# A change to a kernel

A Trainium2 kernel in raw Bass. Each change is traced through the code before it is run; then its result is given, and at the end why.

## The inputs

From the reference program:

~~~python
D_MODEL = 1024
BATCH = 1
SEQ = 256
DEPTH = 2
GRID_W = 64
CTX_LEN = 256
EPS = 1e-6
MLSTM_HEADS = 8
MLSTM_DQK = 64
MLSTM_DV = 64
MLSTM_CONV = 3
MLSTM_CHUNK = 64
DIFF_HEADS = 4
DIFF_DQK = 64
DIFF_DV = 128
ROPE_BASE = 10000.0
Q_BLOCK = 128
CONV_WIDTH = 31
D_FF = 2816
N_EXPERTS = 8
TOP_K = 2
D_FF_EXPERT = 2816
MOE_BLOCK = 128
MQK = MLSTM_HEADS * MLSTM_DQK
MV = MLSTM_HEADS * MLSTM_DV
MG = 4 * MLSTM_HEADS
DQK = DIFF_HEADS * 2 * DIFF_DQK
DVW = DIFF_HEADS * DIFF_DV
OFF_MQ = 0
OFF_MK = OFF_MQ + MQK
OFF_MV = OFF_MK + MQK
OFF_MO = OFF_MV + MV
OFF_MG = OFF_MO + MV
OFF_DQ = OFF_MG + MG
OFF_DK = OFF_DQ + DQK
OFF_DV = OFF_DK + DQK
IN0_WIDTH = OFF_DV + DVW
MIX0_WIDTH = MV + DVW
F32 = jnp.float32
HEAD_DIM = 64
DSA_HEADS = 4
DSA_TOPK = 256
IDX_HEADS = 8
IDX_DIM = 32
FOX_HEADS = 6
NSA_HEADS = 6
NSA_KV_GROUPS = 2
NSA_HPG = NSA_HEADS // NSA_KV_GROUPS
NSA_CMP_LEN = 32
NSA_CMP_STRIDE = 16
NSA_SEL_BLOCK = 64
NSA_SEL_N = 16
NSA_WINDOW = 512
NSA_Q_BLOCK = 64
def setup_inputs(seed=0):
    out = dict(first_inputs(seed))
    for name, value in second_inputs(seed + 1).items():
        if name != "x":
            out[name + "_2"] = value
    return out
def setup_inputs(seed=0):
    import zlib
    import numpy as np
    out = dict(_drawn_inputs(seed))
    spreads = {}
    factors = {'l0_mlstm_norm_g': 3.632,
     'l0_lambda_q2': 2.957,
     'l1_conv_pw1_b': 4.3,
     'l1_conv_dw_b': 3.715,
     'l1_conv_ln_b': 3.53,
     'l1_conv_pw2_b': 3.745,
     'l1_ffn_post_g': 4.037,
     'b_ada_2': 8.0,
     'cmp_pe_2': 8.0,
     'ln_g_2': 3.985,
     'ln_b_2': 3.884}
    for name, (base, spread) in spreads.items():
        noise = np.random.default_rng([zlib.crc32(name.encode()), seed]).standard_normal(out[name].shape)
        drawn = base * np.exp(spread * noise) if base else spread * noise
        out[name] = jnp.asarray(drawn.astype(out[name].dtype))
    for name, factor in factors.items():
        out[name] = (out[name] * factor).astype(out[name].dtype)
    return out
~~~

## The kernel

This version passes the check below. Parts that the changes do not touch are left out, as marked.

~~~python
from contextlib import ExitStack
import math
import numpy as np
import concourse.bass as bass
from concourse import mybir
F32 = mybir.dt.float32
ALU = mybir.AluOpType
ACT = mybir.ActivationFunctionType
AX = mybir.AxisListType.X
P = 128
D = 1024
KT = D // P
T = 256
C = 256
TT = T // P
# ... lines 16 to 20 left out
RING = 9
# ... lines 22 to 27 left out
NC = 15
TOPK = 64
CAP = 98
# ... lines 31 to 35 left out
FFN_CH = 3 * KT * FT // BLOCKS
# ... lines 37 to 48 left out
STREAM_CH = PRE_CH + NE * EXPERT_CH + LAYERS * L2_CH
def const_table():
    i = np.arange(P)
    r, c = i[:, None], i[None, :]
    t = {}
# ... lines 54 to 59 stand in the diff
            k = o % period
            if k < half:
                m[o + half, o] = -1.0
            else:
                m[o - half, o] = 1.0
# ... lines 65 to 68 left out
    tok = np.arange(T, dtype=np.float32)
    row, col = np.floor(tok / 64).astype(np.float32), (tok % 64).astype(np.float32)
    inv_ax = (np.float32(10000.0) ** (-np.arange(0, 32, 2, dtype=np.float32) / 32)).astype(np.float32)
# ... lines 72 to 75 left out
    for name, half in (("64", 32), ("32", 16)):
        inv = (np.float32(10000.0) ** (-np.arange(half, dtype=np.float32) / half)).astype(np.float32)
        ang = inv[i % half][:, None] * tok[None, :]
        t["cos" + name], t["sin" + name] = np.cos(ang), np.sin(ang)
    s = np.arange(T)[None, :]
    t["ncum"] = np.concatenate([-1.0 * (r + P * k <= s) for k in range(TT)], 1)
    cd = np.where(c > r, NEG, 0.0)
    t["cmask"] = np.concatenate([cd, np.zeros((P, P)), cd], 1)
    t["fmask"] = np.concatenate([np.where(c < r, NEG, 0.0)] * 2, 1)
    t["bmask"] = np.concatenate([np.where(c > r, NEG, 0.0)] * 2, 1)
    cend = 16 * np.arange(16)[None, :] + 31
    t["cmpmask"] = np.concatenate([np.where((cend <= r + P * k) & (np.arange(16)[None, :] < NC), 0.0, NEG)
                                   for k in range(TT)], 1)
    t["iota"] = np.broadcast_to(np.arange(CAP)[None, :], (P, CAP))
    return t
def offsets(widths):
    at, out = 0, {}
    for n, w in widths:
        out[n] = (at, w)
        at += w
# ... lines 96 to 102 stand in the diff
           ("mnorm", 4), ("lam", 4), ("dnorm", 4), ("fpre0", 8), ("fpost0", 8), ("mod_b1", 48), ("pre1", 8),
           ("post1", 8), ("pw1_b", 16), ("dw_w", 31 * 8), ("dw_b", 8), ("ln_g", 8), ("ln_b", 8), ("pw2_b", 8),
           ("fpre1", 8), ("fpost1", 8), ("router", 64), ("c2", 8)]
SMALL_AT, SMALL_N = offsets(SMALL_W)
LAYER_W = [("b_ada", 24), ("pe_k", 32), ("pe_v", 32), ("ln_g2", 8), ("ln_b2", 8), ("b_f", 6)]
LAYER_AT, LAYER_N = offsets(LAYER_W)
def interleave(n, m):
    main, side = [], []
    for k in range(n):
        main.append(k + len(side))
        while len(side) < (k + 1) * m // n:
            side.append(k + 1 + len(side))
    return main, side
class Stream:
    def __init__(self, nc, ring, dram, sems):
        self.nc, self.ring, self.dram, self.landed = nc, ring, dram, sems
        self.used = self.issued = 0
        self.total = 0
        self.base = 0
# ... lines 122 to 124 left out
    def chunk(self, g):
        return self.ring[:, (g % RING) * CH:(g % RING + 1) * CH]
    def wait(self, eng, g):
        eng.wait_ge(self.landed[g % RING], 16 * (g // RING + 1))
    def load(self, sp, first, n, freed):
        last = min(first + n + RING, self.total)
        for g in range(self.issued, last):
            old = g - RING
            if old >= first and old - first < n:
                sp.wait_ge(*freed[old - first])
            sp.dma_start(self.chunk(g), self.dram[self.base + g]).then_inc(self.landed[g % RING], 16)
        self.issued = max(self.issued, last)
# ... lines 137 to 141 left out
class Stage:
    def __init__(self, nc, name, sems):
        self.nc, self.name, self.names = nc, name, sems
    def __enter__(self):
        self.stack = ExitStack()
        self.sems = {n: self.stack.enter_context(self.nc.semaphore(f"{self.name}_{n}")) for n in self.names}
        self.inner = ExitStack()
        self.block = self.inner.enter_context(self.nc.Block())
        return self.block, [self.sems[n] for n in self.names]
    def __exit__(self, *a):
        self.inner.close()
        for s in self.sems.values():
            self.nc.gpsimd.sem_clear(s)
        self.nc.all_engine_barrier()
        self.stack.close()
class Chain:
    def __init__(self, eng, sem):
        self.eng, self.sem, self.n = eng, sem, 0
# ... lines 160 to 165 left out
    def sync(self):
        self.eng.wait_ge(self.sem, self.n)
def build(nc, a):
    ctx = ExitStack()
    with ctx:
# ... lines 171 to 191 left out
        PS = ctx.enter_context(nc.psum_tensor("PS", [P, 8, 512], F32))
        UX = U2[:, :, C:C + T]
        UC = U2[:, :, 0:C]
        def const(name):
            at, w = CONST_AT[name]
            return consts[:, at:at + w]
# ... lines 198 to 204 left out
        def area(at, n):
            return arena[:, at:at + n]
# ... lines 207 to 211 left out
        def norm(name, src, scale_of, finish, center=False, eps=EPS, prepare=None):
            sq = area(0, KT * T).rearrange("p (k t) -> p k t", k=KT)
            tmp = area(KT * T, KT * T).rearrange("p (k t) -> p k t", k=KT)
            with Stage(nc, name, ["chain", "sq_ready", "sum_ready", "centred", "var_ready", "std_ready", "scaled", "done"]) as (
                    block, (chain, sq_ready, sum_ready, centred, var_ready, std_ready, scaled, done)):
                def finishing(eng, who):
                    for k in range(KT):
                        if finish[0](k) == who:
                            eng.wait_ge(scaled, k + 1)
                            finish[1](eng, k, tmp[:, k, :]).then_inc(done, 1)
# ... lines 222 to 263 left out
        def plus_bias(dst, b, func=ACT.Identity):
            return (lambda k: "act",
                    lambda act, k, tmp: nc.scalar.activation(dst[:, k, :], tmp, func, bias=b[:, k:k + 1]))
        def modulated(name, src, dst, g, shift, scale):
            norm(name, src, lambda k: coef[:, k:k + 1], plus_bias(dst, shift),
                 prepare=lambda dve, link: link(dve.scalar_tensor_tensor(out=coef[:, 0:KT], in0=scale, scalar=1.0, in1=g,
                                                                         op0=ALU.add, op1=ALU.mult)))
        def residual(name, src, g, gate):
            norm(name, src, lambda k: coef[:, k:k + 1],
                 (lambda k: "pool" if k < 4 else "dve",
                  lambda eng, k, tmp: eng.tensor_tensor(XT[:, k, :], XT[:, k, :], tmp, ALU.add)),
                 prepare=lambda dve, link: link(dve.tensor_tensor(coef[:, 0:KT], gate, g, ALU.mult)))
        class Side:
            def __init__(self, places, parts, acc_at):
                self.places, self.parts = places, parts
                self.vec = [v for n, v, _o, _b in parts for _ in range(n)]
                self.acc = area(acc_at, 4 * 256).rearrange("p (b n) -> p b n", b=4)
            def sum_rows(self, dve, link, z, acc_ready, acc_used):
                ws.wait(dve, self.places[z])
                if z >= 4:
                    dve.wait_ge(acc_used, z - 3)
                w = ws.chunk(self.places[z]).rearrange("p (n k c) -> p n k c", n=2, k=KT)
# ... lines 286 to 293 left out
                ins.then_inc(acc_ready, 1)
            def sum_partitions(self, pe, z, acc_ready, acc_used):
                pe.wait_ge(acc_ready, z + 1)
# ... lines 297 to 299 left out
                ins.then_inc(acc_used, 1)
            def finish(self, dve, acc_used, side_done):
                dve.wait_ge(acc_used, len(self.places))
                at = 0
                for n, _v, out, bias in self.parts:
                    ps = PS[:, 7, 2 * at:2 * at + 2 * n]
                    ins = dve.tensor_copy(out, ps) if bias is None else dve.tensor_tensor(out, ps, bias, ALU.add)
# ... lines 307 to 315 stand in the diff
            n_side = sum(part[0] for part in side[0]) if side else 0
# ... lines 317 to 323 stand in the diff
                if t.matmuls:
                    fills.append(t)
# ... lines 326 to 339 stand in the diff
                def _(pe):
                    z = 0
                    for j, t in enumerate(fills):
                        if t.chunk is not None:
                            ws.wait(pe, first + main[t.chunk])
                        for need in t.needs:
                            wait_done(pe, need)
# ... lines 347 to 355 stand in the diff
                            z += 1
                    for z in range(z, n_side):
                        sd.sum_partitions(pe, z, acc_ready, acc_used)
                def evacuate(eng, who, link):
                    z = 0
                    for t in tasks:
                        if t.engine == who:
                            if t.serial and t.count > 1:
# ... lines 364 to 369 stand in the diff
                                    wait_done(eng, need)
                                t.evacuate(eng, None, link).then_inc(by[who], 1)
                        if who == "dve" and t.matmuls and t.chunk is not None and last[t.chunk] == t.fill and z < n_side:
                            sd.sum_rows(eng, link, z, acc_ready, acc_used)
                            z += 1
                    if who == "dve" and n_side:
                        for z in range(z, n_side):
                            sd.sum_rows(eng, link, z, acc_ready, acc_used)
                        sd.finish(eng, acc_used, side_done)
                @block.scalar
                def _(act):
                    evacuate(act, "act", Chain(act, chain_a))
                @block.vector
                def _(dve):
                    evacuate(dve, "dve", Chain(dve, chain_d))
        def tile_task(k, h, rhs, engine, evacuate, ncols=P, c0=0):
            def matmuls(bank, chunk):
                w = chunk.rearrange("p (n k c) -> p n k c", n=2, k=KT)
                N = rhs.shape[2]
                return [(bank[0:ncols, 0:N], w[:, h, kt, c0:c0 + ncols], rhs[:, kt, :], kt == 0, kt == KT - 1)
                        for kt in range(KT)]
            return Task(k, matmuls, engine, evacuate)
        def token_task(k, lhs, t0, engine, evacuate):
            def matmuls(bank, chunk):
                w = chunk.rearrange("p (n k c) -> p n k c", n=2, k=KT)
                o = bank[:, 0:2 * P].rearrange("p (n c) -> p n c", n=2)
                return [(o, lhs[:, kt, t0:t0 + P], w[:, :, kt, :], kt == 0, kt == KT - 1) for kt in range(KT)]
            return Task(k, matmuls, engine, evacuate)
        def copy_to(dst, n=None, scale=1.0):
            def f(act, bank, link):
                o = dst
                src = bank[0:dst.shape[0], 0:dst.shape[1]] if len(dst.shape) == 2 else \
                    bank[:, 0:dst.shape[1] * dst.shape[2]].rearrange("p (a b) -> p a b", a=dst.shape[1])
                return nc.scalar.activation(o, src, ACT.Copy, scale=scale)
            return f
        def copy_bias(dst, b):
            def f(act, bank, link):
                return nc.scalar.activation(dst, bank[:, 0:dst.shape[1]], ACT.Identity, bias=b)
            return f
        def pointwise(name, steps, prefetch=False):
            with Stage(nc, name, ["step_done"]) as (block, (step_done,)):
                def run(eng, who):
                    for i, (w, f) in enumerate(steps):
                        if w.rstrip("!") == who:
                            assert w == who or steps[i - 1][0].rstrip("!") == who
                            if i and w == who:
                                eng.wait_ge(step_done, i)
                            f(eng).then_inc(step_done, 1)
                    eng.nop()
# ... lines 419 to 441 left out
            def f(dve, bank, link):
                link.go(dve.tensor_tensor(tmp[:, 0, :], bank[:, 0:T], const(sin), ALU.mult))
                link(dve.tensor_tensor(tmp[:, 1, :], x, const(cos), ALU.mult))
                return dve.tensor_tensor(dst, tmp[:, 0, :], tmp[:, 1, :], ALU.add)
            return Task(None, lambda bank, chunk: [(bank[:, 0:T], const(rot), x, True, True)], "dve", f, (need,), serial=True)
        def ffn(name, src, side):
# ... lines 448 to 452 left out
            main, places = interleave(FFN_CH, n_side)
# ... lines 454 to 456 left out
            with Stage(nc, name, ["chain", "pair_ready", "silu_ready", "hidden_done", "w2_chunk", "y_ready", "y_done",
# ... lines 458 to 460 left out
                def _(sp):
                    own = [(pair_ready, m + 1) for m in range(FT)] + [(w2_chunk, q + 1) for q in range(n2 - 1)] + [(y_ready, KT)]
                    freed = dict(zip(main, own))
# ... lines 464 to 466 left out
                def _(pe):
                    for m in range(FT):
                        ws.wait(pe, first + main[m])
# ... lines 470 to 480 left out
                    for o in range(KT):
                        if o >= 3:
                            pe.wait_ge(y_done, o - 2)
                        for m in range(FT):
                            if b % BLOCKS == 0:
                                ws.wait(pe, first + main[FT + b // BLOCKS])
# ... lines 487 to 503 left out
                def _(act):
                    for m in range(FT):
# ... lines 506 to 508 left out
                        nc.scalar.activation(EX[:, m % 2, :], PS[:, m % 4, 0:T], ACT.Silu).then_inc(silu_ready, 1)
                    for o in range(KT):
                        act.wait_ge(y_ready, o + 1)
                        nc.scalar.activation(YT[:, o, :], PS[:, 4 + o % 3, 0:T], ACT.Copy).then_inc(y_done, 1)
# ... lines 513 to 525 left out
        def attention(name, jobs, scale, at):
# ... lines 527 to 555 left out
            with Stage(nc, name, ["chain", "scores", "negmax", "exps", "probs", "turned", "turned_copied", "out_ready", "out_done"]) as (
# ... lines 557 to 596 left out
                def _(dve):
                    link = Chain(dve, chain)
                    for i in range(n + 3):
# ... lines 600 to 609 left out
                        if q >= 0:
                            dve.wait_ge(exps, cum[q])
                            nb = len(jobs[q]["scores"])
# ... lines 613 to 646 left out
                def _(act):
                    for i in range(n + 3):
# ... lines 649 to 660 left out
                        if 0 <= q < n:
# ... lines 662 to 666 left out
                            while z < len(ps):
# ... lines 668 to 671 left out
                                rows, at_ = ps[z][3], ps[z][5]
# ... lines 673 to 677 left out
                        if 0 <= q < n and jobs[q].get("gate") is None:
                            act.wait_ge(out_ready, q + 1)
                            nc.scalar.activation(jobs[q]["out"], out_ps(q), ACT.Copy).then_inc(out_done, 1)
# ... lines 681 to 687 left out
        with Stage(nc, "head", ["small_in", "x_in", "ctx_in", "chain", "zeroed", "vec_ready", "sq_ready", "sum_ready", "var_ready", "std_ready",
# ... lines 689 to 695 left out
            def _(sp):
# ... lines 697 to 700 left out
                for g in range(MOD_FIRST):
                    sp.dma_start(ws.chunk(g), ws.dram[g]).then_inc(landed[g % RING], 16)
# ... lines 703 to 712 left out
            def _(act):
                act.wait_ge(small_in, 32)
                act.wait_ge(zeroed, 1)
                for v, name in enumerate(("c", "c_ctx")):
                    nc.scalar.activation(cs32[:, :, v], sm(name), ACT.Silu).then_inc(vec_ready, 1)
# ... lines 718 to 728 left out
                for k in range(MOD_FIRST):
                    for q in quarter:
                        act.wait_ge(q, k + 1)
                    nc.scalar.activation(part[:, k, :], PS[:, k % 4, 0:2 * P], ACT.Copy).then_inc(part_copied, 1)
# ... lines 733 to 810 left out
            def f(dve, bank, link):
                for z, (s0, d0) in enumerate(segs):
                    x, y = bank[:, s0:s0 + T], dst[:, d0:d0 + T]
                    link(dve.tensor_scalar(y, x, cw[:, 3 * col + 1:3 * col + 2], None, ALU.mult))
                    link(dve.scalar_tensor_tensor(out=y[:, 1:T], in0=x[:, 0:T - 1], scalar=cw[:, 3 * col:3 * col + 1],
                                                  in1=y[:, 1:T], op0=ALU.mult, op1=ALU.add))
                    ins = dve.scalar_tensor_tensor(out=y[:, 0:T - 1], in0=x[:, 1:T], scalar=cw[:, 3 * col + 2:3 * col + 3],
                                                   in1=y[:, 0:T - 1], op0=ALU.mult, op1=ALU.add)
                    if z < len(segs) - 1:
                        link(ins)
                return ins
# ... lines 822 to 841 left out
        def gate_step(engine, f):
            need = gate_steps[-1] if gate_steps else tasks[0]
            gate_steps.append(Task(None, None, engine, lambda e, b, link: f(e), (need,)))
        for engine, f in log_sigmoid_steps(lf, B8, M8):
# ... lines 846 to 870 left out
        for m in range(8):
            dst = dq[:, m, :] if m < 4 else dk[:, m - 4, :]
# ... lines 873 to 912 left out
        with Stage(nc, "mlstm", ["chain", "kq", "mrow", "e_done", "s_done", "num", "h_done"]) as (
# ... lines 914 to 967 left out
            def _(dve):
                link = Chain(dve, chain)
                for i in range(NH + 1):
                    if i < NH:
                        h = i
                        dve.wait_ge(kq, h + 1)
                        for d in range(2):
                            dve.wait_ge(e_done, 10 * h + 5 * d + 5)
                            sc = scores_of(h)
                            full, half, q0 = (2, 3, P) if d == 0 else (3, 2, 0)
# ... lines 978 to 1046 left out
        def out_proj(name, src, dst, bias=None):
# ... lines 1048 to 1067 left out
            def f(act, b, link):
                for w in range(w0, w1):
                    ins = nc.scalar.activation(DG[:, k - ND, w, :], ident, ACT.Copy, scale=dw[:, k, w:w + 1])
                    if w < w1 - 1:
                        link.go(ins)
                link.sync()
                return ins
            return Task(None, None, "act", f, ())
        def convolve_pair(k0):
            def f(dve, b, link):
                for w in range(W):
                    for k in (k0, k0 + 1):
                        x, y = hp[:, k, w:w + T], YT[:, k, :]
                        if w == 0:
                            ins = dve.tensor_scalar(y, x, dw[:, k, 0:1], sm("dw_b", k, 1), ALU.mult, ALU.add)
                        else:
                            dve.wait_ge(link.sem, link.n - 1)
                            ins = dve.scalar_tensor_tensor(out=y, in0=x, scalar=dw[:, k, w:w + 1], in1=y, op0=ALU.mult, op1=ALU.add)
                        if (w, k) != (W - 1, k0 + 1):
                            link.go(ins)
                link.sync()
                return ins
# ... lines 1090 to 1106 left out
            def matmuls(bank, chunk):
                return [(bank[:, 0:T], DG[:, k - ND, w, :], hp[:, k, w:w + T], w == 0, w == W - 1) for w in range(W)]
# ... lines 1109 to 1180 left out
        with Stage(nc, "uturn", ["turned", "copied"]) as (block, (turned, copied)):
            @block.tensor
            def _(pe):
                for j in range(4):
                    t, half = j // 2, j % 2
# ... lines 1186 to 1196 left out
        with Stage(nc, "experts", ["s1_built", "sg_built", "left_done", "right_done", "silu_ready", "hidden", "sg_turned", "pl_copied",
# ... lines 1198 to 1209 left out
            def _(sp):
                for g in range(ws.issued, min(last_ch + RING, ws.total)):
# ... lines 1212 to 1220 left out
                    sp.dma_start(ws.chunk(g), ws.dram[g]).then_inc(landed[g % RING], 16)
# ... lines 1222 to 1224 left out
            def _(pe):
                def hidden_tile(e, m, src, n):
                    w = ws.chunk(first + e * EXPERT_CH + m).rearrange("p (n k c) -> p n k c", n=2, k=KT)
                    for h in range(2):
                        for kt in range(KT):
                            for c, side_done, _y, _g in sides:
                                ins = pe.matmul(PS[c:c + 64, m % 4, h * T:h * T + n], w[:, h, kt, c:c + 64], src[:, kt, 0:n],
                                                start=(kt == 0), stop=(kt == KT - 1))
                                if h == 1 and kt == KT - 1:
                                    ins.then_inc(side_done, 1)
                def down(e, o, n):
                    for m in range(FT):
# ... lines 1237 to 1243 left out
                        for c, side_done, y_done, _g in sides:
# ... lines 1245 to 1248 left out
                            elif b % BLOCKS == BLOCKS - 1:
                                ins.then_inc(side_done, 1)
# ... lines 1251 to 1259 left out
                def turn(e, o):
# ... lines 1261 to 1263 left out
                    pe.transpose(PS[0:CAP, o % 2, 0:P], YF[:, o % 2, 0:CAP], ident).then_inc(turned, 1)
                def place(e, o):
# ... lines 1266 to 1270 left out
                    pe.matmul(PS[:, 2 + o % 2, 0:T], YC[0:CAP, o % 2, :], PL[0:CAP, :], start=True, stop=True).then_inc(placed, 1)
# ... lines 1272 to 1337 left out
            def _(act):
                def silus(e, n):
                    if e:
                        act.wait_ge(hidden, e * FT)
                    for m in range(FT):
# ... lines 1343 to 1346 left out
                        nc.scalar.activation(EX[:, m % 2, 0:n], PS[:, m % 4, 0:n], ACT.Silu).then_inc(silu_ready, 1)
                        if n == CAP and m == 5:
# ... lines 1349 to 1351 left out
                            nc.scalar.activation(PL[0:CAP, :], PS[0:CAP, 7, 0:T], ACT.Copy).then_inc(pl_copied, 1)
                def copy_gathered(e, b):
                    act.wait_ge(gathered_left, 2 * e + b + 1)
                    act.wait_ge(gathered_right, 2 * e + b + 1)
                    nc.scalar.activation(UCT[:, 4 * b:4 * b + 4, :], PS[:, 6 + b, 0:4 * CAP].rearrange("p (k c) -> p k c", k=4),
                                         ACT.Copy).then_inc(u_copied, 1)
                def within_capacity():
                    copy_gathered(0, 0)
                    copy_gathered(0, 1)
                    for e in range(NE):
                        silus(e, CAP)
                        for o in range(KT):
# ... lines 1364 to 1367 left out
                            nc.scalar.activation(YF[:, o % 2, 0:CAP], PS[:, 4 + o % 2, 0:CAP], ACT.Copy).then_inc(y_copied, 1)
# ... lines 1369 to 1372 left out
                def over():
                    for e in range(NE):
# ... lines 1375 to 1378 left out
                        nc.scalar.activation(GB[:, :], PS[:, 6, 0:T], ACT.Copy).then_inc(gb_copied, 1)
# ... lines 1380 to 1386 left out
            def _(dve):
                def one_hot(e, dst, val, built):
                    for t in range(2):
                        dve.tensor_scalar(dst[:, t, :], const("iota"), POS[:, t, e:e + 1], val[:, t, e:e + 1],
                                          ALU.is_equal, ALU.mult).then_inc(built, 1)
# ... lines 1392 to 1397 left out
                def within_capacity():
                    one_hot(0, S1, MK, s1_built)
                    one_hot(0, SG, GA, sg_built)
                    for e in range(NE):
# ... lines 1402 to 1411 left out
                        for o in range(KT):
# ... lines 1413 to 1415 left out
                            dve.tensor_copy(YC[0:CAP, o % 2, :], PS[0:CAP, o % 2, 0:P]).then_inc(yc_copied, 1)
# ... lines 1417 to 1442 left out
                dve.nop()
# ... lines 1444 to 1463 left out
        SCR2 = 12048
        for ly in range(LAYERS):
            def u_apply():
                st = [("dve", lambda e: e.tensor_copy(layer_small[:, :], all_small[:, ly * LAYER_N:(ly + 1) * LAYER_N])),
                      ("dve", lambda e: e.tensor_tensor(mod[:, 0:24], adac[:, ly * 24:(ly + 1) * 24], lsm("b_ada"), ALU.add)),
                      ("dve", lambda e: e.tensor_scalar(coef[:, 0:8], mod[:, 8:16], 1.0, None, ALU.add)),
                      ("dve", lambda e: e.tensor_scalar(coef[:, 8:16], mod[:, 16:24], 1.0, None, ALU.add))]
                for k in range(KT):
                    st.append(("dve!" if k else "dve", lambda e, k=k: e.tensor_scalar(UX[:, k, :], XT[:, k, :], coef[:, k:k + 1], mod[:, k:k + 1],
# ... lines 1473 to 1481 stand in the diff
            rtmp = area(SCR2 + 1928, 2 * T).rearrange("p (b t) -> p b t", b=2)
            ptmp = area(SCR2 + 2440, T)
            lt1, lt2 = (area(SCR2 + at_, 12).rearrange("p (t n) -> p t n", t=2) for at_ in (2696, 2712))
            SBC = area(SCR2 + 2728, 2 * 16).rearrange("p (j n) -> p j n", j=2)
            PBC = area(SCR2 + 2760, 3 * 16).rearrange("p (j n) -> p j n", j=3)
            PT = area(SCR2 + 2808, 2 * 640).rearrange("p (j n) -> p j n", j=2)
            SBW = [U2[:, 6:8, 0:C], area(SCR2 + 4088, 512).rearrange("p (b n) -> p b n", b=2)]
            TH = area(SCR2 + 4600, 2 * T).rearrange("p (j t) -> p j t", j=2)
# ... lines 1490 to 1493 left out
            def add(*args, **kw):
                tasks.append(Task(*args, **kw))
                return tasks[-1]
            def unit(name):
                u = L2_UNITS.index(name)
                return u // 2, u % 2
            def feature_tile(name, dst, func=ACT.Copy):
                k, h = unit(name)
                tasks.append(tile_task(k, h, UX, "act", lambda act, bank, link: nc.scalar.activation(dst, bank[:, 0:T], func)))
                return tasks[-1]
            def tokens(c_, t):
                tasks.append(token_task(unit(f"t{c_}")[0], UX, t * P, "act", copy_to(tokm[:, t, 256 * c_:256 * (c_ + 1)])))
                return tasks[-1]
            r32, r64 = ("rot32", "cos32", "sin32"), ("rot64", "cos64", "sin64")
            def roped(x, dst, r, need):
                tasks.append(rope_task(x, dst, rtmp, *r, need))
# ... lines 1510 to 1515 left out
                link(e.tensor_tensor(fz, fz, fb, ALU.add))
                return e.scalar_tensor_tensor(out=lt1, in0=fz, scalar=-1.0, in1=fz, op0=ALU.mult, op1=ALU.max)
            def build_blocks(z, half):
                def f(dve, b, link):
# ... lines 1520 to 1526 stand in the diff
                _t, at_, n_ = rows[t]
                b0 = 32 * (h % 4)
                def f(dve, bank, link):
                    o, w = isc[:, at_:at_ + n_], tokm[:, t, I_W + h:I_W + h + 1]
                    if h == 0:
                        return dve.tensor_scalar(o, bank[:, 0:n_], 0.0, w, ALU.max, ALU.mult)
                    link(dve.tensor_scalar(ptmp[:, 0:n_], bank[:, 0:n_], 0.0, w, ALU.max, ALU.mult))
# ... lines 1534 to 1548 stand in the diff
                def f(dve, b, link):
                    row = isc[:, at_:at_ + n_]
                    if step == 0:
                        link(dve.tensor_tensor(row, row, const("cmask")[:, at_:at_ + n_], ALU.add))
                    for r in range(2 * step, 2 * step + 2):
                        cur, nxt = (wk[:, (r - 1) % 2, 0:n_] if r else row), wk[:, r % 2, 0:n_]
                        link(dve.max(m8, cur))
                        ins = dve.match_replace(nxt, m8, cur, SEL)
                        if r % 2 == 0 or r == TOPK // 8 - 1:
                            link(ins)
                    if step == TOPK // 16 - 1:
# ... lines 1560 to 1566 stand in the diff
                    link.go(dve.tensor_tensor(foxb[:, h, 0:P], bank[:, 0:P], const("cmask")[:, 0:P], ALU.add))
                    return dve.tensor_tensor(foxb[:, h, P:3 * P], bank[:, 0:T], const("cmask")[:, P:3 * P], ALU.add)
                return add(None, lambda bank, chunk: [(bank[:, 0:T], fz[:, t, h:h + 1].broadcast_to([P, P]), ncum[:, t, :], t == 0, t == 1)
                                                      for t in range(2)], "dve", f, (need,))
            def second_k(bank, chunk):
                return [(bank[:, 0:NC], chunk[:, 8 * P:9 * P], hc[:, 0:NC], True, True)]
            def second_v(bank, chunk):
                return [(bank[0:NC, 0:P], hc[:, NC:2 * NC], chunk[:, 9 * P:10 * P], True, True)]
            def span(t):
                return slice(0, P) if t == 0 else slice(P, 3 * P)
            def keys(t):
                return slice(0, P * (t + 1))
            def vals(c0, t):
                return [tokm[:, s, c0:c0 + 64] for s in range(t + 1)]
            halves = [slice(0, 64), slice(64, P)]
            done = {}
            def softmax_scores(i, job):
# ... lines 1584 to 1592 left out
                def wide_matmuls(bank, chunk):
# ... lines 1594 to 1597 left out
                def one_matmul(b):
                    return lambda bank, chunk: [(bank[:, 0:w], *job["scores"][b], True, True)]
# ... lines 1600 to 1603 left out
                needs = job["needs"] + ((done["exp", i - 2],) if i >= 2 else ())
                if not wide:
                    add(None, one_matmul(0), "dve", lambda dve, bank, link: biased(dve, bank, 0, 1), needs, serial=True)
                    done["scores", i] = add(None, one_matmul(1), "dve", last_in, (), serial=True)
                else:
                    add(None, wide_matmuls, "dve", wide_in, needs, serial=True)
                if wide:
                    def short_matmuls(bank, chunk):
                        q_, k_ = job["scores"][0]
                        return [(bank[:, 0:NC], q_, k_, True, True)]
                    def short_in(dve, bank, link):
                        sb_ = SBC[:, i % 2, 0:NC]
# ... lines 1616 to 1622 left out
            def softmax_exp(i, job):
                S_ = ST[:, i % 3, :]
                def f(act, b, link):
                    n_ = len(job["scores"])
                    for bi in range(n_):
                        ins = nc.scalar.activation(buffer(PBW[i % 3], PBC[:, i % 3, :], job, bi), buffer(SBW[i % 2], SBC[:, i % 2, :], job, bi), ACT.Exp,
                                                   bias=S_[:, 4 + bi:5 + bi], scale=1.0, accum_out=S_[:, 8 + bi:9 + bi])
                        if bi < n_ - 1:
                            link.go(ins)
                    link.sync()
                    return ins
                needs = (done["scores", i],) + ((done["turned", i - 3],) if i >= 3 else ())
# ... lines 1635 to 1637 left out
                def f(dve, b, link):
                    n_ = len(job["scores"])
                    link(dve.tensor_scalar(S_[:, 8:8 + n_], S_[:, 8:8 + n_], 1e-30, None, ALU.max))
                    link(dve.reciprocal(S_[:, 12:12 + n_], S_[:, 8:8 + n_]))
                    if job["coef"] is not None:
                        link(dve.tensor_tensor(S_[:, 12:12 + n_], S_[:, 12:12 + n_], job["coef"], ALU.mult))
                    for bi in range(n_):
                        p_ = buffer(PBW[i % 3], PBC[:, i % 3, :], job, bi)
                        ins = dve.tensor_scalar(p_, p_, S_[:, 12 + bi:13 + bi], None, ALU.mult)
                        if bi < n_ - 1:
                            link.go(ins)
                    link.sync()
                    return ins
# ... lines 1651 to 1658 left out
            def turn_probs(i, job):
                ps = pieces(job)
                for lo in range(0, len(ps), 4):
                    part = ps[lo:lo + 4]
                    def matmuls(bank, chunk, part=part, lo=lo):
                        return [(bank[0:rows_, at_ - lo * P:at_ - lo * P + P],
                                 buffer(PBW[i % 3], PBC[:, i % 3, :], job, bi)[:, k0:k0 + rows_], ident, True, True)
                                for _b, bi, k0, rows_, _v, at_ in part]
                    def f(act, bank, link, part=part, lo=lo):
                        z = 0
                        while z < len(part):
                            e = z + 1
                            while e < len(part) and part[e][3] == part[z][3]:
                                e += 1
                            rows_, at_ = part[z][3], part[z][5]
                            ins = nc.scalar.activation(PT[0:rows_, i % 2, at_:at_ + P * (e - z)],
                                                       bank[0:rows_, at_ - lo * P:at_ - lo * P + P * (e - z)], ACT.Copy)
                            if e < len(part):
                                link.go(ins)
                            z = e
                        link.sync()
                        return ins
                    needs = (done["scale", i],) + ((done["out", i - 2],) if i >= 2 else ())
                    done["turned", i] = add(None, matmuls, "act", f, needs, turn=True)
            def weigh_values(i, job):
# ... lines 1684 to 1686 left out
                def matmuls(bank, chunk):
                    return [(bank[base:base + v.shape[1], 0:P], v, PT[0:rows_, i % 2, at_:at_ + P],
                             z == 0 or ps[z - 1][0] != base, z == len(ps) - 1 or ps[z + 1][0] != base)
                            for z, (base, bi, k0, rows_, v, at_) in enumerate(ps)]
                def f(dve, bank, link):
                    return dve.scalar_tensor_tensor(out=o_, in0=bank[base0:base0 + o_.shape[0], 0:P], scalar=0.5, in1=job["gate"],
                                                    op0=ALU.mult, op1=ALU.mult)
                done["out", i] = add(None, matmuls, "dve", f, (done["turned", i],), serial=True)
            def nsa_job(h, t):
# ... lines 1696 to 1698 left out
                return dict(scores=[(q_, kcT[bq, 0:NC]), (qr_, k_slc[bq, keys(t)]), (qr_, k_win[bq, keys(t)])], width=P * (t + 1),
                            bias=bc(const("cmask")[:, span(t)], 2), short_bias=const("cmpmask")[:, 16 * t:16 * t + NC],
                            coef=tokm[:, t, N_G + h:N_G + 18:6],
                            outs=[(bo, [(1, vals(V_SLC + 64 * g, t)), (2, vals(V_WIN + 64 * g, t)),
                                        (0, [vcn[0:NC, 64 * g:64 * g + 64]])])],
# ... lines 1704 to 1724 left out
            small_cols = tokens(2, 1)
            iw_ready = add(None, None, "dve", lambda e, b, link: e.tensor_scalar(iw, iw, 8.0 ** -0.5, None, ALU.mult), (small_cols,))
            add(None, None, "act", lambda e, b, link: nc.scalar.activation(ng, ng, ACT.Sigmoid), (small_cols,))
            forget = add(None, None, "dve", forget_in, (small_cols,), serial=True)
            kc_t = feature_tile("kc", kc_in)
# ... lines 1730 to 1735 stand in the diff
            forget = add(None, None, "dve", lambda e, b, link: e.scalar_tensor_tensor(out=fz, in0=fz, scalar=0.0, in1=lt2, op0=ALU.min,
                                                                                      op1=ALU.subtract), (forget,), serial=True)
            built += [add(None, None, "dve", build_blocks(1, half), (vc_t,)) for half in range(2)]
            tokens(1, 1)
# ... lines 1740 to 1744 left out
            def gate_tile(m):
                k, h = unit(f"sg{m}")
                th = TH[:, m % 2, :]
                def both(act, bank, link):
                    link.go(nc.scalar.activation(th, bank[:, 0:T], ACT.Tanh, scale=0.5))
                    ins = nc.scalar.activation(sgate[:, m, :], bank[:, 0:T], ACT.Copy)
                    link.sync()
                    return ins
                tasks.append(tile_task(k, h, UX, "act", both))
                if m % 2 in th_used:
                    tasks[-1].needs = (th_used[m % 2],)
# ... lines 1756 to 1764 stand in the diff
                else:
                    qn = feature_tile(f"qn{j - 1}", q_nsa[:, j - 1, :])
# ... lines 1767 to 1773 stand in the diff
            kcT_ready = add(unit("small")[0], second_k, "act", lambda e, b, link: nc.scalar.activation(kcT[:, 0:NC], b[:, 0:NC], ACT.Copy), (compressed,))
            add(unit("small")[0], second_v, "act", lambda e, b, link: nc.scalar.activation(vcn[0:NC, :], b[0:NC, 0:P], ACT.Copy), (compressed,))
            for m in (6, 7):
                search(0, m - 5)
# ... lines 1778 to 1795 left out
            for i in range(len(order) + 2):
                if i < len(order):
                    kind, x, t = order[i]
                    job = {"nsa": nsa_job, "fox": fox_job, "dsa": dsa_job}[kind](x, t)
                    job["needs"] = {"nsa": (nsa_ready, kcT_ready), "fox": tuple(fox_in[2 * x:2 * x + 2]), "dsa": tuple(dsa_in)}[kind]
# ... lines 1801 to 1863 left out
def layer_chunks(w_in, cmp_w1, cmp_w2, w_out):
# ... lines 1865 to 1871 left out
    tok = padded(np.concatenate([s["fox_v"], s["vs"], s["vw"], s["dsa_v"], s["idx_w"], s["nsa_g"], s["fox_f"]], 1), 768)
# ... lines 1873 to 1885 left out
def lay_out(i):
# ... lines 1887 to 1934 left out
        layer.append(np.concatenate([lm[n] for n, _ in LAYER_W], 1))
    t = const_table()
    const = np.concatenate([t[n] for n, _ in CONST_W], 1).astype(f)
# ... lines 1938 to 1952 left out
~~~

## The check

Each version is built for the chip and then run in the instruction-level simulator with its race detector on. The run must end, and the outputs must be finite and agree with the reference within bounds. A version can fail by a data race, a semaphore race, a deadlock, NaN or inf, wrong values, a read of memory that it has not written, or a refusal by the build. The simulator fills memory that was never written with NaN and refuses most reads of bytes that still belong to an earlier tile.

## Change 1, to the kernel above

~~~diff
--- before.py
+++ after.py
@@ -54,6 +54,7 @@
     t["ones"] = np.ones((P, P))
     t["ident"] = (r == c) * 1.0
     t["sel"] = (i[:, None] % 32 == np.arange(2)[None, :]) * 1.0
+    t["sel16"] = (i[:, None] % 32 == np.arange(16)[None, :]) * 1.0
     def rot(half, period):
         m = np.zeros((P, P))
         for o in range(P):
@@ -96,7 +97,7 @@
     return out, at
 CONST_W = [("ones", P), ("ident", P), ("sel", 2), ("rot_ax", P), ("rot64", P), ("rot32", P), ("cos_ax", T), ("sin_ax", T),
            ("cos64", T), ("sin64", T), ("cos32", T), ("sin32", T), ("ncum", TT * T), ("cmask", 3 * P),
-           ("fmask", T), ("bmask", T), ("cmpmask", TT * 16), ("iota", CAP)]
+           ("fmask", T), ("bmask", T), ("cmpmask", TT * 16), ("iota", CAP), ("sel16", 16)]
 CONST_AT, CONST_N = offsets(CONST_W)
 CONST_FIRST = 2 * P + 2
 SMALL_W = [("c", 8), ("c_ctx", 8), ("mod_b0", 48), ("pre0", 8), ("post0", 8), ("gate_b", 4), ("conv_w", 24),
@@ -307,9 +308,10 @@
                     ins.then_inc(side_done, 1)
                     at += n
         class Task:
-            def __init__(self, chunk, matmuls, engine, evacuate, needs=(), serial=False, turn=False):
+            def __init__(self, chunk, matmuls, engine, evacuate, needs=(), serial=False, turn=False, columned=0):
                 self.chunk, self.matmuls, self.engine, self.evacuate = chunk, matmuls, engine, evacuate
                 self.needs, self.serial, self.turn, self.count = needs, serial, turn, None
+                self.columned = columned
         def project(name, n, tasks, side=None):
             first = ws.used
             nb = 7 if side else 8
@@ -317,7 +319,7 @@
             main, places = interleave(n, n_side)
             sd = Side([first + p for p in places], *side) if side else None
             count = {"act": 0, "dve": 0}
-            fills, last = [], {}
+            fills, last, emptied = [], {}, {}
             for t in tasks:
                 count[t.engine] += 1
                 t.count = count[t.engine]
@@ -326,14 +328,17 @@
                     t.fill = len(fills)
                     if t.chunk is not None:
                         last[t.chunk] = len(fills)
-            with Stage(nc, name, ["chain_d", "chain_a", "bank_full", "act_done", "dve_done", "acc_ready", "acc_used", "side_done"]) as (
-                    block, (chain_d, chain_a, bank_full, act_done, dve_done, acc_ready, acc_used, side_done)):
+                    if t.columned:
+                        emptied[t.chunk] = t
+            with Stage(nc, name, ["chain_d", "chain_a", "bank_full", "act_done", "dve_done", "acc_ready", "acc_used", "side_done",
+                              "column0", "column1", "column2"]) as (
+                    block, (chain_d, chain_a, bank_full, act_done, dve_done, acc_ready, acc_used, side_done, *columns)):
                 by = {"act": act_done, "dve": dve_done}
                 def wait_done(eng, t):
                     eng.wait_ge(by[t.engine], t.count)
                 @block.sync
                 def _(sp):
-                    freed = {main[k]: (bank_full, last[k]) for k in range(n)}
+                    freed = {main[k]: (by[emptied[k].engine], emptied[k].count) if k in emptied else (bank_full, last[k]) for k in range(n)}
                     freed.update({p: (acc_ready, z + 1) for z, p in enumerate(places)})
                     ws.load(sp, first, n + n_side, [freed[p] for p in range(n + n_side)])
                 @block.tensor
@@ -347,9 +352,15 @@
                         if j >= nb:
                             wait_done(pe, fills[j - nb])
                         chunk = None if t.chunk is None else ws.chunk(first + main[t.chunk])
-                        for o, l, r, s, e in t.matmuls(PS[:, j % nb, :], chunk):
-                            ins = pe.transpose(o, l, r) if t.turn else pe.matmul(o, l, r, start=s, stop=e)
-                        ins.then_inc(bank_full, 1)
+                        if t.columned:
+                            for c, o, l, r, s, e in t.matmuls(PS[:, j % nb, :], chunk):
+                                ins = pe.matmul(o, l, r, start=s, stop=e, tile_position=(0, 32 * c))
+                                if e:
+                                    ins.then_inc(bank_full if c == 3 else columns[c], 1)
+                        else:
+                            for o, l, r, s, e in t.matmuls(PS[:, j % nb, :], chunk):
+                                ins = pe.transpose(o, l, r) if t.turn else pe.matmul(o, l, r, start=s, stop=e)
+                            ins.then_inc(bank_full, 1)
                         k = t.chunk
                         if k is not None and last[k] == j + 1 and z < k and z < n_side:
                             sd.sum_partitions(pe, z, acc_ready, acc_used)
@@ -364,6 +375,8 @@
                                 eng.wait_ge(by[who], t.count - 1)
                             if t.matmuls:
                                 eng.wait_ge(bank_full, t.fill)
+                                for column in columns if t.columned else ():
+                                    eng.wait_ge(column, t.columned)
                                 t.evacuate(eng, PS[:, (t.fill - 1) % nb, :], link).then_inc(by[who], 1)
                             else:
                                 for need in t.needs:
@@ -1473,9 +1486,8 @@
                                                                      ALU.mult, ALU.add)))
                 return st
             pointwise("u2", u_apply())
-            hc1 = area(SCR2, 32)
-            hc = area(SCR2 + 32, 32)
-            kb = area(SCR2 + 64, 2 * 480).rearrange("p (z l c) -> p z l c", z=2, l=32)
+            hc = area(SCR2 + 6136, 32)
+            kb = [area(at_, 1024).rearrange("p (l c) -> p l c", l=32) for at_ in (SCR2, SCR2 + 5112)]
             isc = area(SCR2 + 1024, 384)
             wk = area(SCR2 + 1408, 2 * 256).rearrange("p (j n) -> p j n", j=2)
             m8 = area(SCR2 + 1920, 8)
@@ -1520,7 +1532,7 @@
                     src, pe_ = ((kc_in, "pe_k"), (vc_in, "pe_v"))[z]
                     tok = src[:, 16 * half:16 * half + 16 * NC].rearrange("p (c l) -> p l c", l=16)
                     pos = lsm(pe_, 16 * half, 16).unsqueeze(2).broadcast_to([P, 16, NC])
-                    return dve.tensor_tensor(kb[:, z, 16 * half:16 * half + 16, :], tok, pos, ALU.add)
+                    return dve.tensor_tensor(kb[z][:, 16 * half:16 * half + 16, 0:NC], tok, pos, ALU.add)
                 return f
             rows = [(0, 0, P), (1, P, 2 * P)]
             def index_head(t, h, *needs):
@@ -1534,15 +1546,18 @@
                     return dve.tensor_tensor(o, o, ptmp[:, 0:n_], ALU.add)
                 return add(None, lambda bank, chunk: [(bank[:, 0:n_], q_idx[b0:b0 + 32, h // 4, t * P:(t + 1) * P], k_idx[b0:b0 + 32, 0:n_],
                                                        True, True)], "dve", f, needs, serial=True)
+            sums = wk.rearrange("p j n -> p (j n)").rearrange("p (z f n) -> p z f n", z=2, f=2)
             def half_sum(z, half, need):
                 def matmuls(bank, chunk):
-                    return [(bank[:, 0:NC], chunk[:, l * P:(l + 1) * P], kb[:, z, 16 * half + l, :], l == 0, l == 15) for l in range(16)]
-                def f(dve, bank, link):
-                    s_ = slice(NC * z, NC * (z + 1))
-                    if half == 0:
-                        return dve.tensor_copy(hc1[:, s_], bank[:, 0:NC])
-                    return dve.tensor_tensor(hc[:, s_], hc1[:, s_], bank[:, 0:NC], ALU.add)
-                return add(unit(f"c{2 * z + half}")[0], matmuls, "dve", f, (need,), serial=True)
+                    return [(c, bank[32 * c:32 * c + 32, 0:P], kb[z][:, 16 * half + 4 * r + c, :], chunk[:, (4 * r + c) * P:(4 * r + c + 1) * P],
+                             r == 0, r == 3) for r in range(4) for c in range(4)]
+                return add(unit(f"c{2 * z + half}")[0], matmuls, "act",
+                           lambda act, bank, link: nc.scalar.activation(sums[:, z, half, :], bank[:, 0:P], ACT.Copy), (need,), columned=2 * z + half + 1)
+            def whole_sum(needs):
+                def matmuls(bank, chunk):
+                    return [(bank[:, NC * z:NC * (z + 1)], sums[:, z, half, :], const("sel16")[:, 0:NC], half == 0, half == 1)
+                            for z in range(2) for half in range(2)]
+                return add(None, matmuls, "act", lambda act, bank, link: nc.scalar.activation(hc[:, 0:2 * NC], bank[:, 0:2 * NC], ACT.Silu), needs)
             SEL = -3.0e38
             def search(t, step):
                 _t, at_, n_ = rows[t]
@@ -1560,7 +1575,7 @@
                         link(dve.tensor_scalar(nxt, nxt, SEL, NEG, ALU.not_equal, ALU.mult))
                         ins = dve.tensor_tensor(dsab[:, at_:at_ + n_], nxt, const("cmask")[:, at_:at_ + n_], ALU.add)
                     return ins
-                return add(None, None, "dve", f, (), serial=True)
+                return add(None, None, "dve", f, (compressed,), serial=True)
             ncum = const("ncum").rearrange("p (k s) -> p k s", k=2)
             def fox_bias(h, need):
                 def f(dve, bank, link):
@@ -1730,6 +1745,8 @@
             forget = add(None, None, "act", lambda e, b, link: nc.scalar.activation(lt1, lt1, ACT.Exp, scale=-1.0), (forget,))
             forget = add(None, None, "dve", lambda e, b, link: e.tensor_scalar(lt1, lt1, 1.0, None, ALU.add), (forget,))
             vc_t = feature_tile("vc", vc_in)
+            for z in range(2):
+                add(None, None, "dve", lambda dve, b, link, z=z: dve.memset(kb[z][:, :, NC:32], 0.0))
             built = [add(None, None, "dve", build_blocks(0, half), (kc_t,)) for half in range(2)]
             forget = add(None, None, "act", lambda e, b, link: nc.scalar.activation(lt2, lt1, ACT.Ln), (forget,))
             tokens(1, 0)
@@ -1756,9 +1773,9 @@
                 th_used[m % 2] = add(None, None, "dve", lambda dve, b, link: dve.scalar_tensor_tensor(
                     out=sgate[:, m, :], in0=th, scalar=1.0, in1=sgate[:, m, :], op0=ALU.add, op1=ALU.mult), (tasks[-1],), serial=True)
             th_used = {}
-            need, dst = None, None
+            need, dst, summed = None, None, []
             for j in range(4):
-                compressed = half_sum(j // 2, j % 2, built[j])
+                summed.append(half_sum(j // 2, j % 2, built[j]))
                 index_heads(2)
                 if j == 0:
                     need, dst = feature_tile("ks", k_slc), (k_slc, k_slc)
@@ -1767,7 +1784,7 @@
                     roped(*dst, r64, need)
                     need, dst = qn, (q_nsa[:, j - 1, :], qr_nsa[:, j - 1, :])
                 index_heads(2)
-            compressed = add(None, None, "act", lambda e, b, link: nc.scalar.activation(hc[:, 0:2 * NC], hc[:, 0:2 * NC], ACT.Silu), (compressed,))
+            compressed = whole_sum(tuple(summed))
             gate_tile(5)
             nsa_ready = roped(*dst, r64, need)
             search(0, 0)
~~~

### Trace

1. Hunks in order:
   - `const_table` gains `sel16`, [128,16].
   - `CONST_W` gains the same name at its end.
   - `Task` gains `columned`.
   - `project` gains `emptied` and three semaphores `column0..2`; the SP `freed` pair changes for columned chunks.
   - The PE gets a column-tiled branch, and the evacuator gets waits on `columns`.
   - `hc1` goes, `hc` moves to SCR2+6136, and `kb` becomes two [P,32,32] areas at SCR2 and SCR2+5112.
   - `build_blocks` writes columns 0:NC of `kb[z]`.
   - `half_sum` swaps its operands and evacuates on act into `sums`, a view of `wk`. `whole_sum` is new.
   - `search` needs `compressed`.
   - Two memsets are added, and the j loop collects `summed`.

2. Constants. `i[:, None] % 32 == np.arange(16)[None, :]` is (128,16), matching width 16. `lay_out` concatenates by `CONST_W`, and `CONST_FIRST` = 258 still ends after `sel`. Since `sel16` is last, no earlier offset moves. It costs 64 bytes per partition. The head lines that load the rest are left out; `cmpmask` and `iota` already come through that second part.

3. Arithmetic of `half_sum`. For (r,c), l = 4r+c, so r,c in 0..3 give each l in 0..15 once. The weights are `chunk[:, l*P:(l+1)*P]`, as before. Stationary is [128,32], moving is [128,128], and output is 32 partitions × 128 columns at partition 32c. Row 32c+n holds block n's partial over l congruent to c. `whole_sum` takes `sums[:, z, half, :]` (K=128, M=128 features) against `sel16[:,0:15]`, giving out[f,n] = sum over c of row 32c+n. Two halves accumulate. This equals the old hc1 + bank sum, followed by Silu. The values agree.

4. PSUM bits. Do the four interleaved starts erase each other? Starts at r=0 are issued for c=0,1,2,3 in one bank. The Trainium skill's PSUM page says `first_mm` clears the bank only over the 32-partition quadrants written; c=0 clears 0-31, c=3 clears 96-127. They are disjoint. In `whole_sum` the order is (z0,h0 start),(z0,h1),(z1,h0 start),(z1,h1). The second start clears bits after z=0's last add, leaving data in columns 0:15 intact, and z=1 overwrites 15:30. No later add lands on z=0. This closes too.

5. Tile legality. `tile_position=(0, 32*c)` goes with operands that start at partition 0 and output at 32c. The TensorE page of the Trainium skill requires the column to match the output's start partition, at 0/32/64/96. Values 0, 32, 64, 96 qualify. Output width 128 fp32 is 512 bytes, inside a 2 KiB bank. Different column tiles may share a bank; the row tile is the same for all four.

6. Completion of the four tiles. Stops happen at r=3: c=0,1,2 increment `columns[0..2]` and c=3 increments `bank_full`. The total on `bank_full` remains one per fill, so `t.fill` stays right. Tasks j=0..3 have `columned` = 2z+half+1 = 1,2,3,4, issued in that order, so column0 reads 1 after j=0 and 4 after j=3. Act waits `bank_full >= fill` and all three columns, so no tile is unfinished when it reads. A later increment only raises the value past the threshold. Nonzero `columned` holds for j=0 as well (1, not 0).

7. Next `bank_full` increment. Could a following task's increment overtake tile c=3's? Index-head matmuls use row tiles `b0` across all 128 output columns, so they share sub-arrays with column 3, and the skill states MATMULs complete in program order. Bank reuse takes `wait_done(pe, fills[j - nb])`, which resolves to act's count and therefore implies every column.

8. Ring release. Could SP refill a chunk that tiles 0..2 still read? `freed` now gives `(act_done, emptied[k].count)`, reached only after act saw all columns. Each half sum reads 16*P = 2048 columns, the full span of two units with KT=8, so no other tile shares the chunk. Deadlock would require the half-sum evacuation to depend on a chunk nine places ahead; act's earlier tasks come from earlier list entries, and the matmul needs only `built[j]`. No cycle appears.

9. `kb` initialisation. Each l row is 32 wide: `build_blocks` writes 0:15 and the memset writes 15:32, over all 32 l. Memsets are DVE tasks ahead of every `built` task, so waiting for `built[j].count` on `dve_done` covers them. The lambda binds `z=z`. Rows 15..31 are therefore zero and meet no NaN in the K=128 sum. Memset and block writes are disjoint, so their adjacency on DVE carries no hazard.

10. Addresses. kb[0] is 1024 floats, SCR2..+1024, where `isc` begins. TH occupies 4600..5112, kb[1] 5112..6136, `hc` 6136..6168. Printed areas do not overlap. The arena size and lines 1490-1493 are left out, so the end at 12048+6168 = 18216 cannot be checked. `hc1` has no remaining printed reader.

11. `wk` aliasing. `sums` is 2*2*128 = 512 floats, exactly `wk`. Does `search` overwrite it before PE reads? Printed calls `search(0, 0)` and `search(0, m - 5)` come after `compressed = whole_sum(...)`. Each waits for `compressed` on act, whose evacuation follows the PE reads. The name is resolved when `search` is called, by then this layer's task. The previous layer's `search` is behind the stage barrier. PE reads `sums` only after all four tasks in `summed` are done.

12. `hc`. Act writes `hc[:,0:30]` straight from PSUM with Silu; `second_k` and `second_v` both need `compressed`. Dropping `serial` from half sums removes a DVE self-wait only: act writes separate 128-column slices. DVE index heads retain their own serial waits, and counts are recomputed from the task list.

13. Weighing. Riskiest is act's read of all four quadrants after column-tiled matmuls, closed by `for column in columns if t.columned else (): eng.wait_ge(column, t.columned)`; the chunk refill is closed by the act count. What remains open is the unseen arena extent. The forecast is that it passes.

Verdict before the run: it passes the check (chance of passing: 82 in 100).

### Result

The version passed the check. It also gave the right result on a Trainium2 chip.

## Why change 1 passed

A near version failed with a semaphore race:

~~~text
SemaphoreRace: PE (I-29461) increments semaphore 158:layer2_bank_full from 14 to 15 and is not ordered after SP (I-29293)'s wait for it >= 12, which can be met by PE (I-29421) (incremented it to 12) and also by this update: on hardware the wait may pass after either.
~~~

From that version to this one:

~~~diff
--- before.py
+++ after.py
@@ -332,5 +332,5 @@
                         emptied[t.chunk] = t
             with Stage(nc, name, ["chain_d", "chain_a", "bank_full", "act_done", "dve_done", "acc_ready", "acc_used", "side_done",
-                              "column0", "column1", "column2", "column3"]) as (
+                              "column0", "column1", "column2"]) as (
                     block, (chain_d, chain_a, bank_full, act_done, dve_done, acc_ready, acc_used, side_done, *columns)):
                 by = {"act": act_done, "dve": dve_done}
@@ -357,6 +357,5 @@
                                 ins = pe.matmul(o, l, r, start=s, stop=e, tile_position=(0, 32 * c))
                                 if e:
-                                    ins.then_inc(columns[c], 1)
-                            pe.nop().then_inc(bank_full, 1)
+                                    ins.then_inc(bank_full if c == 3 else columns[c], 1)
                         else:
                             for o, l, r, s, e in t.matmuls(PS[:, j % nb, :], chunk):
~~~

The delicate place is the single `bank_full` count, shared by ordinary and column-tiled fills. SP frees chunks on it through `freed`, so each value must stand for finished matmuls in order. The line that keeps this is `ins.then_inc(bank_full if c == 3 else columns[c], 1)`. The increment rides on the last-issued tile's matmul. Per the Trainium skill's TensorE page, matmuls complete in program order. The other three tiles have their own counts, and the act evacuation waits for them with `eng.wait_ge(column, t.columned)`.

The near version put the increment on `pe.nop().then_inc(bank_full, 1)`. The skill's PSUM page states the deciding rule: a nop runs on the sequencer, which waits only until earlier instructions are dispatched, so its increment can come before an earlier matmul's.

The message fits. SP's wait for 12, meant for PE (I-29421), could also be met by PE (I-29461), the update from 14 to 15. Likely I-29461 is such a nop, since the message does not name its kind. If it fires early, it stands in for an unfinished fill, and SP may reload a ring chunk that PE still reads.

The trace in hindsight. The forecast was right. Steps 6 and 7 decided it: one `bank_full` increment per fill, carried by a matmul, with completion in program order. A phrase in step 8 is false: "the matmul needs only `built[j]`". PE also waits for its chunk with `ws.wait` and for `fills[j - nb]`. Both point to earlier work, so the conclusion stands. Step 13 ranked act's four-quadrant read as riskiest, while the near run failed on the `bank_full` order that step 7 had closed. Steps 2 and 10 rested on left-out lines for the constant load and arena size; the build and run settle both.

To carry over. When a TensorE change moves a semaphore increment, check that it sits on the last-issued matmul and not on a trailing `nop`. Then check every wait on that count, including an SP wait that frees a weight chunk for other fills.
